# A change to a kernel

A Trainium2 kernel in raw Bass. Each change is traced through the code before it is run; then its result is given, and at the end why.

## The inputs

From the reference program:

~~~python
D_MODEL = 1024
BATCH = 1
SEQ = 256
DEPTH = 2
CHUNK = 64
Q_BLOCK = 128
MLA_HEADS = 8
MLA_NOPE = 64
MLA_ROPE = 32
MLA_V = 64
Q_LORA = 384
KV_LORA = 256
ROPE_THETA = 10000.0
SB_HEADS = 8
SB_DIM = 64
C_HEADS = 16
C_DIM = 64
LEFT_CHUNKS = 8
BAND = (LEFT_CHUNKS + 1) * CHUNK
REL_CLIP = 256
D_FF = -(-8 * D_MODEL // (3 * 256)) * 256
EVEN_IN = Q_LORA + KV_LORA + MLA_ROPE + 3 * SB_HEADS * SB_DIM
MIX_EVEN = MLA_HEADS * MLA_V + SB_HEADS * SB_DIM
MIX_ODD = C_HEADS * C_DIM
N_EVEN = (DEPTH + 1) // 2
N_ODD = DEPTH // 2
RMS_EPS = 1e-6
DEPTH_2 = 1
HEAD_DIM = 64
W_BR = D_MODEL // 2
N_BRANCH = 3
H_A = W_BR // HEAD_DIM
MOBA_BLOCK = 256
MOBA_TOPK = 3
MOBA_QCHUNK = 32
DIL_PAIRS = ((128, 1), (512, 4), (2048, 16))
N_DIL = len(DIL_PAIRS)
H_B = W_BR // HEAD_DIM
DIL_QCHUNK = 64
H_C = W_BR // HEAD_DIM
KV_C = 2
SWA_WINDOW = 128
N_BUCKETS = 32
REL_MAX_DIST = 2048
H_TOT = H_A + N_DIL * H_B + H_C
OFF_A = 0
OFF_B = H_A
OFF_C = H_A + N_DIL * H_B
EPS = 1e-6
def setup_inputs(seed=0):
    out = dict(first_inputs(seed))
    for name, value in second_inputs(seed + 1).items():
        if name != "x":
            out[name + "_2"] = value
    return out
def setup_inputs(seed=0):
    import zlib
    import numpy as np
    out = dict(_drawn_inputs(seed))
    spreads = {}
    factors = {'ev_g_cq': 8.0,
     'ev_g_ckv': 6.355,
     'od_rel_bias': 4.66,
     'ln_g_2': 8.0,
     'qk_g_2': 8.0,
     'sinks_2': 189.834,
     'rel_bias_2': 2.863}
    for name, (base, spread) in spreads.items():
        noise = np.random.default_rng([zlib.crc32(name.encode()), seed]).standard_normal(out[name].shape)
        drawn = base * np.exp(spread * noise) if base else spread * noise
        out[name] = __import__('jax').numpy.asarray(drawn.astype(out[name].dtype))
    for name, factor in factors.items():
        out[name] = (out[name] * factor).astype(out[name].dtype)
    return out
~~~

## The kernel

This version passes the check below. Parts that the changes do not touch are left out, as marked.

~~~python
import math
from contextlib import ExitStack
import numpy as np
import concourse.bass as bass
from concourse import mybir
P = 128
TB = 2
S = TB * P
D = 1024
KT = D // P
FF = 2816
FT = 256
# ... lines 13 to 15 left out
HD = 64
# ... lines 17 to 22 left out
STICK_TOP = 30.0 * HD ** 0.5
# ... lines 24 to 37 left out
        self.bank = 0
# ... lines 39 to 43 left out
def build_program(nc, x, w_in0, w_uq, w_ukv, w_out0, w_qkv, rel_band, w_out1, w_gate, w_up, w_down, g_final,
# ... lines 45 to 52 left out
    with ctx:
        def sb(name, shape, dt=f32):
            return ctx.enter_context(nc.sbuf_tensor(name, shape, dt))
        def sem(name):
            return ctx.enter_context(nc.semaphore(name))
        h = sb("h", [P, TB, D])
        uT_hi = sb("uT_hi", [P, KT, S], f32r)
        uT_lo = sb("uT_lo", [P, KT, S], f32r)
        oT_hi = sb("oT_hi", [P, KT, S], f32r)
        oT_lo = sb("oT_lo", [P, KT, S], f32r)
# ... lines 63 to 69 left out
        prT = sb("prT", [P, 2, 2, 384])
# ... lines 71 to 73 left out
        ident = sb("ident", [P, P])
# ... lines 75 to 124 left out
        acc = [ctx.enter_context(nc.psum_tensor(f"acc{i}", [P, 512], f32)) for i in range(4)]
        pair_ps = ctx.enter_context(nc.psum_tensor("pair_ps", [P, 2, 512], f32))
        turn_ps = ctx.enter_context(nc.psum_tensor("turn_ps", [P, 2, 512], f32))
        qkT_ps, out_ps = acc[2], acc[3][:, :]
        turn_banks = [turn_ps[:, 0, :], turn_ps[:, 1, :]]
        pair_banks = [pair_ps[:, 0, :], pair_ps[:, 1, :]]
        acc_banks = [acc[0][:, :], acc[1][:, :]]
        stream_banks = {norm: pair_banks + ([acc[0][:, :], acc[2][:, :]] if norm in (FFN0, FFN1) else turn_banks)
# ... lines 133 to 135 left out
        side_banks = [acc[2][:, :], acc[3][:, :]]
        mla_banks = [pair_banks[0], pair_banks[1], side_banks[0], pair_banks[0], pair_banks[1],
                     turn_banks[0], turn_banks[1], turn_banks[0]]
        mla_probs = [logit[:, t, :, :] for t in range(3)] + [keeps[0]]
        def probs_of(kind, t):
# ... lines 141 to 148 stand in the diff
        first_full = sem("first_full")
        second_full = sem("second_full")
        first_hi = sem("first_hi")
# ... lines 152 to 162 left out
        turned = sem("turned")
# ... lines 164 to 178 left out
        logit_read = sem("logit_read")
# ... lines 180 to 183 left out
        prT_act = sem("prT_act")
        prT_dve = sem("prT_dve")
        normed = sem("normed")
        out_done = sem("out_done")
        out_hi = sem("out_hi")
        out_read = sem("out_read")
# ... lines 190 to 217 left out
        def since(e, s, v):
            if isinstance(v, int) and v <= 0:
                return
            e.wait_ge(s, v)
# ... lines 222 to 227 left out
        def _(sp):
# ... lines 229 to 271 left out
            def unit_in_halves(kt0):
                v = view(4, 512)
                for k0, full in ((0, (first_full, second_full)[n.slot]), (2, raw_full[n.slot])):
                    for i in range(2):
                        sp.dma_start(v[:, k0:k0 + 2, 256 * i:256 * i + 256],
                                     rows(w_in0, kt0 + k0, 2, bass.ds(672 + 512 * i, 256))).then_inc(full, 16)
# ... lines 278 to 321 left out
        def _(pool):
# ... lines 323 to 336 left out
            pool.dma_start(class_rows[:, P - 1:S - 1], thin[16:32, :]).then_inc(rel_stored, 16)
# ... lines 338 to 352 left out
            for g in range(2, 4):
                pool.wait_ge(unit_used, FFN_UNITS[1] + 2 + 7 * g)
                pool.dma_start(bias[:, g, :, 0:P], bass.AP(class_rows.tensor, 8 * (g - 2) * (S - 1),
                                                           [[1, P], [S - 1, 8], [1, P]])).then_inc(bias_full[g], 16)
# ... lines 357 to 374 left out
        def _(pe):
# ... lines 376 to 379 left out
            mm, transpose = nc.tensor.matmul, nc.tensor.transpose
# ... lines 381 to 416 left out
            def unit_in_halves(kt0, between=None):
                count = kt0 // 4 + 1
                for k0, ready in ((0, first_lo), (2, lo_done)):
# ... lines 420 to 423 left out
                    for blk in range(TB):
                        last = kt0 + k0 == 6
# ... lines 426 to 455 left out
            def turn(tile, nkt, banks):
                for k in range(nkt):
# ... lines 458 to 460 left out
                    if k % 2 or k == nkt - 1:
                        done.then_inc(turned, 1)
                        n.bank = n.bank + 1
            def turn_part(norm, blk, part):
                for kt in range(4 * part, 4 * part + 4):
                    c0 = (kt % 2) * S + blk * P
                    done = transpose(stream_banks[norm][kt // 2][:, c0:c0 + P], h[:, blk, P * kt:P * kt + P], ident[:, :])
                    if blk == 1 and kt % 2:
                        done.then_inc(turned, 1)
# ... lines 470 to 483 left out
            def closing_unit(kt0, ahead=0, norm=None):
# ... lines 485 to 515 left out
                n.fresh = n.bank
                n.bank = n.bank + 4
                n.h = added + 4
            def turn_tokens(t, bank):
                for i in range(4):
                    src = qkv[:, i // 2, i % 2, P * (t % 4):P * (t % 4) + P]
                    done = transpose(bank[:, P * i:P * i + P], src, ident[:, :])
                done.then_inc(qkT_done, 1)
                n.turn = n.turn + 1
            def turn_heads(tile, t, bank):
                for i in range(4):
                    done = transpose(bank[0:MLA_QK, P * i:P * i + P], tile[:, i % 2, 2 * t + i // 2, :], ident[:, :])
                done.then_inc(qkT_done, 1)
# ... lines 529 to 557 stand in the diff
                    c0 = P + HD * (t % 4 // 2)
                    return window_kvs[:, blk, c0:c0 + HD]
                return qkv[:, 2, blk, c0:c0 + HD]
            def values(kind, t, pair0):
# ... lines 562 to 569 stand in the diff
                        v = v_mla[:, blk, c0:c0 + HD] if kind == "mla" else value_columns(t, blk, c0)
                        if kind == "classes":
                            done = mm(bank[HD * j:HD * j + HD, P * blk:P * blk + P], v,
                                      prT[:, t % 2, j, P * blk:P * blk + P], start=True, stop=True, skip_group_check=True)
                            continue
                        done = mm(bank[HD * j:HD * j + HD, P * blk:S], v,
                                  prT[:, t % 2, j, S * blk:S * blk + S - P * blk],
                                  start=blk == 0, stop=blk == 1, skip_group_check=True)
                done.then_inc(out_done, 1)
            def turn_outputs(t, pair0, turn0, outs):
                pe.wait_ge(out_copied, pair0 + (t + 1) - 16)
                pe.wait_ge(out_read, pair0 + t)
                pe.wait_ge(qkT_read, turn0 + 4)
                for blk in range(TB):
                    done = transpose(qkT_ps[:, P * blk:P * blk + P], outs[t % 2][:, P * blk:P * blk + P], ident[:, :])
# ... lines 585 to 599 left out
            def project_and_attend(widths, kind, qk, copied, outs=head_outs, closing=None, classes=False):
# ... lines 601 to 603 left out
                for width in widths:
                    for k0 in (0, 4):
                        def between(blk, s=s):
                            if s == 0 and blk == 1:
                                group_ready(qk, copied)
                                pe.wait_ge(out_read, pair0)
# ... lines 610 to 634 left out
            def halves(x_hi, x_lo, kts, width, first, last, between):
                def run(blk):
                    for step in between[blk]:
                        step()
                chunk_unit(x_hi, x_lo, kts, width, first, last, run)
            def chunk_of(width, *between):
                for i, k0 in enumerate((0, 4)):
                    halves(uT_hi, uT_lo, range(k0, k0 + 4), width, k0 == 0, k0 == 4, between[2 * i:2 * i + 2])
# ... lines 643 to 654 left out
            def band_mixer():
                pair0, turn0, copied = n.pair, n.turn, 2 * n.chunk
                def turned(t, after):
                    def run():
                        pe.wait_ge(acc_read, copied + after)
                        since(pe, qkT_read, turn0 + t)
                        turn_tokens(t, qkT_ps[:, :])
                    return run
                def logs(t):
                    return lambda: logits("band", t, pair0, turn0)
                def probs(t):
                    return lambda: turn_probs("band", t, pair0)
                def vals(t):
                    def run():
                        pe.wait_ge(acc_read, copied + (6 if t < 4 else 12))
                        values("band", t, pair0)
# ... lines 671 to 697 stand in the diff
                n.pair = pair0 + 8
                pe.wait_ge(out_read, n.pair)
                closing_unit(6, 3, FFN1)
            def first_mixer():
                def distances():
                    pe.wait_ge(tables, 32)
                    pe.wait_ge(gains_full, 32)
                    mm(acc[2][0:40, 0:REL], tabT[:, :], onehot[:, :], start=True, stop=True).then_inc(tab_done, 1)
                def stick_turns(t0, copied):
                    def run():
                        pe.wait_ge(acc_read, copied)
                        if t0 == 0:
                            pe.wait_ge(rel_ready, 1)
                        else:
                            pe.wait_ge(turned_lo, n.bank)
                        for j in range(2):
                            turn_tokens(t0 + j, side_banks[j])
                    return run
                def sb_logits(t):
                    return lambda: logits("sb", t, 0, 0)
                def sb_probs(t):
                    return lambda: turn_probs("sb", t, 0)
                def sb_values(t):
                    def run():
                        pe.wait_ge(acc_read, 10)
                        values("sb", t, 0)
                    return run
                def turn_cq():
# ... lines 726 to 728 left out
                def turn_ckv():
# ... lines 730 to 732 left out
                def turn_queries(t):
                    def run():
                        if t < 2:
                            pe.wait_ge(qk_ready, 1)
                            pe.wait_ge(logit_read, 4)
                        turn_mla(q_mla, t, t)
                    return run
# ... lines 740 to 748 left out
                def out_piece(i, blk, halves=(0, 1), first=False, last=False):
                    return output_piece(order[i], i, blk, halves, first, last)
                none = ()
# ... lines 752 to 768 stand in the diff
                pe.wait_ge(lo_done, n.unit + 1)
                pe.wait_ge(out_read, 4)
# ... lines 771 to 773 left out
                logits("mla", 0, 4, 8)
# ... lines 775 to 777 left out
                logits("mla", 1, 4, 8)
                out_piece(1, 0, (0,))
                turn_keys(3)
                logits("mla", 2, 4, 8)
# ... lines 782 to 788 left out
                pe.wait_ge(logit_read, 8)
# ... lines 790 to 792 left out
                pe.wait_ge(out_read, 6)
# ... lines 794 to 800 left out
                pe.wait_ge(out_read, 8)
# ... lines 802 to 862 left out
            for g in range(3):
                project_and_attend((512, 512, 512), ("last", "last", "classes")[g], g * 2 + 3, g * 6 + 36,
                                   classes=g > 0)
# ... lines 866 to 871 left out
            def turn_full():
                pe.wait_ge(logit_read, n.pair + 4)
# ... lines 874 to 878 left out
            for i in range(3):
                if i:
                    turn_branch(i, turn_banks)
                for half in range(2):
# ... lines 883 to 885 left out
                    if step == 1:
                        pe.wait_ge(out_read, n.pair)
                    pe.wait_ge(turned_lo, n.bank)
# ... lines 889 to 894 left out
            pe.wait_ge(turned_lo, n.bank)
# ... lines 896 to 901 left out
            pe.wait_ge(turned_lo, n.bank)
# ... lines 903 to 905 left out
        def _(act):
# ... lines 907 to 910 left out
            act.dma_start(ident[:, :], identity).then_inc(ident_full, 16)
# ... lines 912 to 920 left out
            def round_unit(ahead=2, width=UNIT):
# ... lines 922 to 924 left out
                activation(w_hi[:, slot, 0:width], w_raw[:, slot, 0:width], ACT.Copy).then_inc(hi_done, 1)
            def raw_target(n, ahead):
                return n.raw_base + ((n.raw_local + ahead) // RING + 1) * 32
            def slot_step(width=UNIT, ahead_exists=True):
                if ahead_exists:
                    round_unit(2, width)
                n.next_unit()
                n.raw_local += 1
# ... lines 933 to 936 left out
            def split_banks(dst, kt0, nkt, banks, norm=None):
                for k0 in range(0, nkt, 2):
                    m = min(2, nkt - k0)
                    act.wait_ge(turned, n.bank + 1)
# ... lines 941 to 950 left out
            def root_of(sums, ln, y, count):
                link(activation(ln, sums, ACT.Ln, bias=eps[:, 0:1], scale=1.0 / count))
                activation(y, ln, ACT.Exp, scale=-0.5).then_inc(root, 1)
# ... lines 954 to 994 left out
            def copy_pair(t):
                bank = qk_banks[t]
                act.wait_ge(qkT_done, n.turn + 1)
                activation(qkT[:, t, 0:S], bank[:, 0:S], ACT.Copy, scale=g_now[:, 0:1])
                activation(qkT[:, t, S:2 * S], bank[:, S:2 * S], ACT.Copy,
                           scale=g_now[:, 1:2]).then_inc(qkT_read, 1)
                n.turn = n.turn + 1
            def keep_odds(t):
                odds, keep = logit[:, t % 3, :, :], keeps[t % 2]
                act.wait_ge(logit_read, t + 1)
                link(activation(odds, odds, ACT.Exp, scale=HD ** -0.5))
                since(act, prob_done, t - 1)
                link(activation(keep, odds, ACT.Ln, bias=1.0))
                activation(keep, keep, ACT.Exp, scale=-1.0).then_inc(keep_done, 1)
            def exponentiate(kind, t, pair0, head0):
                act.wait_ge(max_done, pair0 + (t + 1) - 4)
                pr = probs_of(kind, t)
                for blk in range(TB):
                    cols = block_cols(kind, blk)
                    for j in range(2):
                        head = slice(2 * (t % 4) + j, 2 * (t % 4) + j + 1)
# ... lines 1016 to 1028 stand in the diff
                if 2 <= s:
                    copy_probs(s - 2, pair0, kind)
            def project(chunks, early=0):
# ... lines 1032 to 1042 left out
            def project_and_attend(chunks, kind, head0=0, gains=None, prefetch=(UNIT,) * 6, after={}, outs=head_outs, late=(),
                                   classes=False):
                pair0 = n.pair
                n.classes = classes
                def copy_outputs(t):
                    act.wait_ge(out_done, pair0 + (t + 1))
# ... lines 1049 to 1051 left out
                    activation(dst, src, ACT.Copy).then_inc(out_copied, 1)
# ... lines 1053 to 1083 left out
            def heads_copy(half):
                def run(blk):
                    dst = qkv[:, 0:2, blk, 256 * half:256 * half + 256]
                    copy_part(blk, [(dst, acc[blk][:, :].rearrange("p (i c) -> p i c", i=2), ACT.Copy,
                                     scale_of(blk))])
                return run
            def v_copy(blk):
                copy_part(blk, [(qkv[:, 2, blk, :], acc[blk][:, :], ACT.Copy, scale_of(blk))])
            def turned_copy(dst, bank):
                act.wait_ge(qkT_done, n.turn + 1)
                activation(dst, bank[0:dst.shape[0], :], ACT.Copy).then_inc(qkT_read, 1)
                n.turn = n.turn + 1
            def band_mixer():
                pair0 = n.pair
                def turned(t):
                    turned_copy(qkT[:, t % 4, :], qkT_ps[:, :])
# ... lines 1100 to 1108 stand in the diff
                copy(0)
                copy(1)
                slot_step()
                turned(0)
                slot_step()
# ... lines 1114 to 1124 stand in the diff
                v_copy(0)
# ... lines 1126 to 1154 stand in the diff
                v_copy(0)
# ... lines 1156 to 1171 stand in the diff
                def cq_copy(blk):
                    copy_part(blk, [(cq[:, blk, :], acc[blk][:, 0:384], ACT.Copy, scale_of(blk))])
                def ckv_copy(blk):
                    copy_part(blk, [(ckv[:, blk, :], acc[blk][:, 0:256], ACT.Copy, scale_of(blk)),
                                    (k_rot[:, blk, :], acc[blk][:, 256:288], ACT.Copy, scale_of(blk))])
                def uq_copy(i):
                    def run(blk):
                        copy_part(blk, [(q_mla[:, blk, 4 * i:4 * i + 4, :].rearrange("p n c -> p (n c)"),
                                         acc[blk][:, 0:384], ACT.Copy, scale_of(blk))])
                    return run
                def ukv_copy(i):
                    def run(blk):
                        src = acc[blk][:, :].rearrange("p (n c) -> p n c", c=128)
                        copy_part(blk, [(k_mla[:, blk, 4 * i:4 * i + 4, 0:HD], src[:, :, 0:HD], ACT.Copy, scale_of(blk)),
                                        (v_mla[:, blk, 256 * i:256 * i + 256].rearrange("p (n c) -> p n c", c=HD),
# ... lines 1187 to 1199 left out
                copy = heads_copy(0)
                copy(0)
                copy(1)
# ... lines 1203 to 1210 left out
                mean_squares(CQ, cq, 384)
                keep_odds(1)
                slot_step(1152)
# ... lines 1214 to 1223 stand in the diff
                ckv_copy(0)
                keep_odds(2)
                ckv_copy(1)
# ... lines 1227 to 1231 left out
                split_banks(uT_hi, 0, 2, side_banks, CKV)
                v_copy(0)
                v_copy(1)
                act.wait_ge(rel_stored, 16 * 3)
                scaled_by(CQ)
# ... lines 1237 to 1263 stand in the diff
                mla_copy(4)
                slot_step()
                mla_copy(5)
                exponentiate("mla", 0, 4, 0)
# ... lines 1268 to 1284 stand in the diff
            def copy_qkv(i, banks=acc[0:2]):
                def done():
                    if i < 2:
                        since(act, qkT_done, n.turn)
                    else:
                        since(act, out_done, n.used)
                    copy_chunk(plain(lambda blk: qkv[:, i, blk, :], banks=banks))
                return done
            def head_norm(i):
                since(act, summed, n.sums)
# ... lines 1295 to 1321 left out
            def swiglu():
                n0, b0 = n.written, n.bank
                def gate(c):
# ... lines 1325 to 1330 left out
                    activation(hid_e, hid_e, ACT.Exp, scale=-1.0).then_inc(gate_exp, 1)
                def split_hidden(c, kt=0):
                    act.wait_ge(turned, b0 + c + 1)
# ... lines 1334 to 1358 left out
            def half_of(unit, half):
# ... lines 1360 to 1362 left out
                activation(w_hi[:, unit, c], w_raw[:, unit, c], ACT.Copy).then_inc(hi_done if half else first_hi, 1)
# ... lines 1364 to 1417 left out
            def sigmoid():
                act.wait_ge(acc_read, n.chunk * 2)
                link(activation(square[:, :, :], square[:, :, :], ACT.Ln, bias=1.0))
                activation(square[:, :, :], square[:, :, :], ACT.Exp, scale=-1.0).then_inc(gate_exp, 1)
# ... lines 1422 to 1431 left out
            def factors(i, lo, hi):
                def run():
                    act.wait_ge(comb_d, i + 1)
                    activation(comb[:, lo:hi, :, :], comb[:, lo:hi, :, :], ACT.Exp).then_inc(comb_a, 1)
                return run
            def gate_exponentials(step):
                since(act, swish_done, 3) if step == 0 else act.wait_ge(gated, step)
# ... lines 1439 to 1465 left out
        def _(dve):
# ... lines 1467 to 1474 left out
            def split_unit(ahead=2, width=UNIT):
                slot = (n.slot + ahead) % RING
                dve.wait_ge(hi_done, n.unit + (ahead + 1))
                v.tensor_tensor(w_lo[:, slot, 0:width], w_raw[:, slot, 0:width],
                                w_hi[:, slot, 0:width].bitcast(f32), ALU.subtract).then_inc(lo_done, 1)
            def slot_step(width=UNIT, ahead_exists=True):
                if ahead_exists:
                    split_unit(2, width)
                n.next_unit()
            def split_banks(hi, lo, kt0, nkt, banks, norm=None):
                for k0 in range(0, nkt, 2):
                    m = min(2, nkt - k0)
                    dve.wait_ge(turned_hi, n.bank + 1)
# ... lines 1488 to 1522 left out
            def add_quarter(i, unit=0):
# ... lines 1524 to 1530 left out
                v.tensor_tensor(h[:, blk, c], acc[2 * blk + half][:, :], h[:, blk, c], ALU.add).then_inc(h_ready, 1)
            def change_stream(norm):
# ... lines 1533 to 1537 left out
                split_banks(uT_hi, uT_lo, 2, 2, banks[1:], norm)
                slot_step()
                split_banks(uT_hi, uT_lo, 4, 4, banks[2:], norm)
# ... lines 1541 to 1543 left out
            def maxima(kind, t, pair0, head0, bias_of):
                pr = probs_of(kind, t)
                dve.wait_ge(logit_done, pair0 + (t + 1))
                since(dve, prT_done, pair0 + max(t - 2, 0) if kind != "mla" else pair0)
                if kind == "classes":
                    class_maxima(t, pr[:, :, 0:S].rearrange("p j (b c) -> p j b c", b=TB), pair0, bias_of)
                    return
# ... lines 1551 to 1557 stand in the diff
                for blk in range(TB):
                    done = v.tensor_reduce(negmax8[:, blk, 2 * (t % 4):2 * (t % 4) + 2], pr[:, :, key_cols(blk)[0]],
                                           op=ALU.max, axis=AX.X, negate=True)
                done.then_inc(max_done, 1)
# ... lines 1562 to 1568 stand in the diff
                v.tensor_reduce(negmax8[:, :, 2 * t:2 * t + 2].rearrange("p b j -> p j b"), pr, op=ALU.max, axis=AX.X,
                                negate=True).then_inc(max_done, 1)
            def stick_odds(t):
                pr = logit[:, t % 3, :, :]
                dve.wait_ge(logit_done, t + 1)
# ... lines 1574 to 1580 stand in the diff
            def stick_left(t):
                dve.wait_ge(keep_done, t + 1)
                for blk in range(TB):
                    cols = key_cols(blk)[0]
                    width = cols.stop - cols.start
                    for j in range(2):
                        done = v.tensor_tensor_scan(sticks[t % 2][:, j, cols][:, ::-1], keeps[t % 2][:, j, cols][:, ::-1],
                                                    ones[:, 0:width], 1.0, ALU.mult, ALU.mult)
                link(done)
# ... lines 1590 to 1599 stand in the diff
                for blk in range(TB):
                    for j in range(2):
                        pr = probs_of(kind, t)[:, j, key_cols(blk)[0]]
                        done = v.tensor_scalar_mul(pr, pr, rtotal[:, t % 2, blk, j:j + 1])
                done.then_inc(normed, 1)
            def outputs(kind, t, pair0, kt0):
# ... lines 1606 to 1611 stand in the diff
                v.tensor_scalar_mul(heads[:, :, bass.ds(head0 + 2 * t, 2), :], o, 1.0).then_inc(out_read, 1)
                if t == 3:
# ... lines 1614 to 1622 left out
            def attention_step(kind, s, pair0, head0, bias_of):
                if s < 4:
                    maxima(kind, s, pair0, head0, bias_of)
                if 1 <= s < 5:
                    copy_probs(s - 1, pair0, kind)
            def band_mixer():
                pair0 = n.pair
                def table(t, cols):
                    return bias[:, 2 + t // 4, 2 * (t % 4):2 * (t % 4) + 2, back(cols)]
                def tops(t):
                    maxima("band", t, pair0, None, table)
# ... lines 1634 to 1642 stand in the diff
                tops(0)
                tops(1)
# ... lines 1645 to 1673 stand in the diff
                norm(6)
                slot_step()
                norm(7)
# ... lines 1677 to 1687 stand in the diff
                for s in range(6):
                    if s >= early:
                        slot_step()
# ... lines 1691 to 1694 left out
            def project_and_attend(units, kind, head0=0, bias_of=None, done={}, prefetch=(UNIT,) * 6, after_unit={}, late=(), closing={}, last=True):
# ... lines 1696 to 1735 left out
            def first_mixer():
# ... lines 1737 to 1744 left out
                def query_turns():
                    dve.wait_ge(acc_read, 14)
                    x = q_mla[:, :, :, HD:MLA_QK]
# ... lines 1748 to 1752 left out
                v.tensor_tensor(rel_f, acc[2][0:40, 0:REL], dist_m, ALU.add).then_inc(rel_ready, 1)
                dve.wait_ge(rel_ready, 1)
                v.tensor_copy(thin, rel_f[:, P - 1:REL:2]).then_inc(thinned, 1)
                dve.wait_ge(consts, CONSTS)
# ... lines 1757 to 1778 stand in the diff
                stick_weights(3)
                split_banks(uT_hi, uT_lo, 0, 2, side_banks, CKV)
                slot_step(1152)
                latent_scales()
# ... lines 1783 to 1798 stand in the diff
                maxima("mla", 0, 4, 0, mask)
                maxima("mla", 1, 4, 0, mask)
# ... lines 1801 to 1816 stand in the diff
                n.pair = 8
                n.qk = 1
            def swiglu(norm):
                n0, b0, e0 = n.handed, n.bank, n.exps
                def gate(c):
                    dve.wait_ge(gate_exp, e0 + c + 1)
                    step_ps = turn_ps if isinstance(c, int) and c == 0 else pair_ps
# ... lines 1824 to 1829 left out
                    since(dve, turned, b0 + c)
                    v.tensor_tensor(hid, up_ps, hid_g, ALU.mult).then_inc(u_ready, 1)
                def split_hidden(c, kt=0):
                    dve.wait_ge(turned_hi, b0 + c + 1)
                    lo, hi = [t[:, kt:kt + 2, :].rearrange("p k t -> p (k t)") for t in (oT_lo, oT_hi)]
                    v.tensor_tensor(lo, turn_ps[:, 0, :], hi.bitcast(f32), ALU.subtract).then_inc(turned_lo, 1)
# ... lines 1836 to 1905 left out
            def swish_gate(i):
                n.exps += 1
                dve.wait_ge(gate_exp, n.exps)
                v.tensor_tensor(swish[:, i, :, :], swish[:, i, :, :], square[:, :, :], ALU.mult)\
                    .then_inc(swish_done, 1)
            def window_keys():
# ... lines 1912 to 1920 left out
                scale = stat[:, 2, 0:4].rearrange("p (b n) -> p b n", b=TB)
# ... lines 1922 to 1996 left out
            for i in range(3):
                if i:
                    split_banks(oT_hi, oT_lo, 4 * (i % 2), 4, turn_banks)
                for half in range(2):
# ... lines 2001 to 2012 left out
                    dve.wait_ge(gate_exp, n.exps)
# ... lines 2014 to 2075 left out
~~~

## The check

Each version is built for the chip and then run in the instruction-level simulator with its race detector on. The run must end, and the outputs must be finite and agree with the reference within bounds. A version can fail by a data race, a semaphore race, a deadlock, NaN or inf, wrong values, a read of memory that it has not written, or a refusal by the build. The simulator fills memory that was never written with NaN and refuses most reads of bytes that still belong to an earlier tile. The race detector takes semaphore waits and drains, with what follows from them, as order. Queue order serves between TensorE's matmuls and transposes, except in the row-tile case below; on another engine it does not order a compute instruction's write after an earlier compute instruction's read, whatever the distance. It also counts as data races, when nothing orders them, two engines on one PSUM bank and 32-partition quadrant, reads included; two matmuls from different row tiles of one tiling mode into one bank and quadrant; and two Pool instructions in which different Q7 cores both read or both write the same 16 partitions, the cores being counted from each operand's start partition. A wait on an engine's compute instruction covers its earlier compute instructions. Most reads of SBUF or PSUM bytes last written under another tensor's name are refused, padding included.

## Change 1, to the kernel above

~~~diff
--- before.py
+++ after.py
@@ -141,8 +141,18 @@
             return mla_probs[t] if kind == "mla" else logit[:, t % 3, :, :]
         def branch_banks(i, half):
             return acc[2:4] if (i, half) != (0, 0) else acc[0:2]
+        def logit_tile(kind, t):
+            return turn_ps if kind in ("sb", "band") and t % 2 else pair_ps
+        def prob_tile(kind, t):
+            return pair_ps if (kind, t) == ("band", 5) else turn_ps
         def out_bank(kind, t):
-            return pair_banks[t % 2] if kind == "mla" or (kind == "band" and t > 3) else out_ps
+            if kind in ("sb", "band"):
+                return two_outs(t - t % 2)[:, S * (t % 2):S * (t % 2) + S]
+            return pair_banks[t % 2] if kind == "mla" else out_ps
+        def two_outs(t):
+            return acc[3][:, :] if t < 4 else pair_banks[t // 2 - 2]
+        copied_ahead = {"band": {3: 1, 5: 4, 7: 5}, "sb": {3: 2}}
+        read_ahead = {"band": {0: 2, 1: 4, 4: 6, 5: 7, 6: 8}, "sb": {0: 2, 2: 4}}
         x_loaded = [sem(f"x_loaded{i}") for i in range(TB)]
         ident_full = sem("ident_full")
         gains_full = sem("gains_full")
@@ -529,29 +539,39 @@
                 n.turn = n.turn + 1
             def logits(kind, t, pair0, turn0):
                 pe.wait_ge(qkT_read, turn0 + (t + 1))
-                since(pe, logit_read, pair0 + t)
+                if kind in copied_ahead:
+                    if t % 2 == 0:
+                        since(pe, logit_read, pair0 + t - 1)
+                    if t in copied_ahead[kind]:
+                        pe.wait_ge(prT_act, pair0 + copied_ahead[kind][t])
+                        pe.wait_ge(prT_dve, pair0 + copied_ahead[kind][t])
+                else:
+                    since(pe, logit_read, pair0 + t)
                 for j in range(2):
                     if kind == "mla":
                         q, k = [tile[0:MLA_QK, t, S * j:S * j + S] for tile in (qkT, kT_mla)]
                     else:
                         q, k = [qkT[HD * j:HD * j + HD, t % 4, S * i:S * i + S] for i in range(2)]
-                    mm(pair_ps[:, j, 0:128], q[:, 0:128], k[:, 0:128], start=True, stop=True)
+                    mm(logit_tile(kind, t)[:, j, 0:128], q[:, 0:128], k[:, 0:128], start=True, stop=True)
                     if kind == "classes":
-                        done = mm(pair_ps[:, j, 128:256], q[:, 128:256], k[:, 128:256], start=True, stop=True)
+                        done = mm(logit_tile(kind, t)[:, j, 128:256], q[:, 128:256], k[:, 128:256], start=True, stop=True)
                     else:
-                        done = mm(pair_ps[:, j, 128:384], q[:, 128:256], k, start=True, stop=True)
+                        done = mm(logit_tile(kind, t)[:, j, 128:384], q[:, 128:256], k, start=True, stop=True)
                 done.then_inc(logit_done, 1)
             def turn_probs(kind, t, pair0):
                 if kind == "mla" or kind == "band":
                     pe.wait_ge(normed, pair0 + (t + 1) - 4)
                 else:
                     pe.wait_ge(prob_done, pair0 + (t + 1))
-                since(pe, prT_act, pair0 + t)
-                since(pe, prT_dve, pair0 + t)
+                if kind in read_ahead and t in read_ahead[kind]:
+                    pe.wait_ge(logit_read, pair0 + read_ahead[kind][t])
+                else:
+                    since(pe, prT_act, pair0 + t)
+                    since(pe, prT_dve, pair0 + t)
                 for j in range(2):
                     for i in range(prob_width(kind) // P):
-                        done = transpose(turn_ps[:, j, P * i:P * i + P], probs_of(kind, t)[:, j, P * i:P * i + P],
-                                         ident[:, :])
+                        done = transpose(prob_tile(kind, t)[:, j, P * i:P * i + P],
+                                         probs_of(kind, t)[:, j, P * i:P * i + P], ident[:, :])
                 done.then_inc(prT_done, 1)
             def value_columns(t, blk, c0):
                 if n.window:
@@ -562,8 +582,10 @@
                 pe.wait_ge(prT_act, pair0 + (t + 1))
                 pe.wait_ge(prT_dve, pair0 + (t + 1))
                 bank = out_bank(kind, t)
-                if kind != "last" and kind != "classes":
-                    since(pe, out_read, pair0 + t if bank is out_ps else pair0 + t - 1)
+                if kind == "mla":
+                    since(pe, out_read, pair0 + t - 1)
+                elif kind in read_ahead and t < 4:
+                    since(pe, out_read, pair0 + t - t % 2)
                 for blk in range(TB):
                     for j in range(2):
                         c0 = P * (t % 4) + HD * j
@@ -671,27 +693,27 @@
                     return run
                 none = ()
                 chunk_of(512, none, none, none, none)
-                chunk_of(512, none, (turned(0, 2),), (turned(1, 2),), (logs(0),))
-                chunk_of(512, (logs(1),), (turned(2, 4),), (turned(3, 4), probs(0)), (logs(2),))
-                chunk_of(512, (logs(3), probs(1)), (vals(0),), (probs(2), vals(1)), (probs(3), vals(2)))
-                chunk_of(512, none, (turned(4, 8), vals(3)), (turned(5, 8),), (logs(4),))
-                chunk_of(512, (logs(5),), (turned(6, 10),), (turned(7, 10), probs(4)), (logs(6),))
-                logs(7)()
+                chunk_of(512, none, (turned(0, 2),), (turned(1, 2),), (logs(0), logs(1)))
+                chunk_of(512, none, (turned(2, 4),), (turned(3, 4), probs(0)), (logs(2), logs(3)))
+                chunk_of(512, none, (probs(1),), (vals(0), vals(1)), (probs(2),))
+                chunk_of(512, (probs(3),), (turned(4, 8),), (turned(5, 8),), (logs(4), logs(5), vals(2), vals(3)))
+                chunk_of(512, none, (turned(6, 10),), (turned(7, 10), probs(4)), (logs(6), logs(7)))
                 probs(5)()
                 pe.wait_ge(out_read, pair0 + 4)
                 pe.wait_ge(qkT_read, turn0 + 8)
                 pe.wait_ge(lo_done, n.unit + 1)
                 output_piece(0, 0, 1, first=True)
-                pe.wait_ge(logit_read, pair0 + 8)
+                pe.wait_ge(prT_act, pair0 + 6)
+                pe.wait_ge(prT_dve, pair0 + 6)
                 vals(4)()
+                vals(5)()
                 probs(6)()
                 output_piece(0, 0, 0, first=True).then_inc(unit_used, 1)
-                vals(5)()
                 probs(7)()
                 output_piece(2, 1, 0)
                 vals(6)()
+                vals(7)()
                 output_piece(2, 1, 1).then_inc(unit_used, 1)
-                vals(7)()
                 pe.wait_ge(out_read, pair0 + 6)
                 output_piece(4, 2, 0)
                 output_piece(4, 2, 1).then_inc(unit_used, 1)
@@ -752,17 +774,17 @@
                 unit_in_halves(0)
                 unit_in_halves(4, distances)
                 n.chunk = n.chunk + 1
-                chunk_of(384, none, (stick_turns(0, 2),), (sb_logits(0),), none)
-                chunk_of(512, (sb_logits(1),), none, (turn_cq,), (sb_probs(0),))
-                chunk_of(288, (sb_probs(1),), (stick_turns(2, 6),), none, (sb_logits(2),))
-                chunk_of(512, none, (sb_logits(3),), (turn_ckv,), none)
+                chunk_of(384, none, (stick_turns(0, 2),), (sb_logits(0), sb_logits(1)), none)
+                chunk_of(512, none, none, (turn_cq,), (sb_probs(0),))
+                chunk_of(288, (sb_probs(1),), (stick_turns(2, 6),), none, (sb_logits(2), sb_logits(3)))
+                chunk_of(512, none, none, (turn_ckv,), none)
                 pe.wait_ge(turned_lo, n.bank - 1)
-                halves(oT_hi, oT_lo, range(3), 384, True, True, (none, (sb_values(0),)))
-                halves(oT_hi, oT_lo, range(3), 384, True, True, ((sb_probs(2),), (sb_values(1),)))
+                halves(oT_hi, oT_lo, range(3), 384, True, True, (none, (sb_values(0), sb_values(1))))
+                halves(oT_hi, oT_lo, range(3), 384, True, True, ((sb_probs(2),), none))
                 pe.wait_ge(turned_lo, n.bank)
-                halves(uT_hi, uT_lo, range(2), 512, True, True, (none, (sb_probs(3), sb_values(2))))
+                halves(uT_hi, uT_lo, range(2), 512, True, True, ((sb_probs(3),), none))
                 halves(uT_hi, uT_lo, range(2), 512, True, True,
-                       (none, (turn_queries(0), turn_queries(1), sb_values(3))))
+                       ((sb_values(2), sb_values(3)), (turn_queries(0), turn_queries(1))))
                 turn_queries(2)()
                 turn_queries(3)()
                 turn_keys(0)
@@ -1016,13 +1038,17 @@
                         done = activation(pr[:, j, cols], pr[:, j, cols], ACT.Exp,
                                           bias=negmax8[:, blk, head], accum_out=total8[:, blk, head])
                 done.then_inc(prob_done, 1)
-            def copy_probs(t, pair0, kind=None):
+            def copy_probs(t, pair0, kind):
                 act.wait_ge(prT_done, pair0 + (t + 1))
                 width = prob_width(kind)
-                activation(prT[:, t % 2, 0, 0:width], turn_ps[:, 0, 0:width], ACT.Copy).then_inc(prT_act, 1)
+                activation(prT[:, t % 2, 0, 0:width], prob_tile(kind, t)[:, 0, 0:width], ACT.Copy).then_inc(prT_act, 1)
             def round_outputs(kind, t, pair0, kt0):
                 act.wait_ge(out_done, pair0 + (t + 1))
                 activation(oT_hi[:, kt0 + t, :], out_bank(kind, t)[:, 0:S], ACT.Copy).then_inc(out_hi, 1)
+            def round_two(kind, t, pair0, kt0):
+                act.wait_ge(out_done, pair0 + (t + 2))
+                activation(oT_hi[:, kt0 + t:kt0 + t + 2, :].rearrange("p k t -> p (k t)"), two_outs(t), ACT.Copy)\
+                    .then_inc(out_hi, 2)
             def attention_step(kind, s, pair0, head0):
                 if 1 <= s < 5:
                     exponentiate(kind, s - 1, pair0, head0)
@@ -1100,9 +1126,9 @@
                 def exps(t):
                     exponentiate("band", t, pair0, 0)
                 def probs(t):
-                    copy_probs(t, pair0)
+                    copy_probs(t, pair0, "band")
                 def outs(t):
-                    round_outputs("band", t, pair0, 0)
+                    round_two("band", t, pair0, 0)
                 slot_step()
                 slot_step()
                 copy = heads_copy(0)
@@ -1114,11 +1140,11 @@
                 turned(1)
                 copy = heads_copy(1)
                 copy(0)
+                exps(0)
                 copy(1)
-                exps(0)
-                slot_step()
+                slot_step()
+                exps(1)
                 turned(2)
-                exps(1)
                 slot_step()
                 turned(3)
                 probs(0)
@@ -1126,29 +1152,27 @@
                 exps(2)
                 v_copy(1)
                 slot_step()
+                exps(3)
                 probs(1)
+                slot_step()
+                copy = heads_copy(0)
                 outs(0)
-                exps(3)
-                slot_step()
+                copy(0)
                 probs(2)
-                outs(1)
-                copy = heads_copy(0)
-                copy(0)
+                copy(1)
                 probs(3)
-                outs(2)
-                copy(1)
                 slot_step()
                 turned(4)
-                outs(3)
                 slot_step()
                 turned(5)
                 copy = heads_copy(1)
                 copy(0)
+                exps(4)
+                outs(2)
                 copy(1)
-                exps(4)
-                slot_step()
+                slot_step()
+                exps(5)
                 turned(6)
-                exps(5)
                 slot_step()
                 turned(7)
                 probs(4)
@@ -1156,16 +1180,14 @@
                 exps(6)
                 v_copy(1)
                 probs(5)
-                slot_step()
                 exps(7)
+                slot_step()
                 outs(4)
                 probs(6)
                 slot_step()
-                outs(5)
                 probs(7)
+                slot_step()
                 outs(6)
-                slot_step()
-                outs(7)
                 n.pair = pair0 + 8
                 slot_step()
             def first_mixer():
@@ -1214,10 +1236,10 @@
                 split_banks(oT_hi, 0, 3, side_banks, CQ)
                 copy = heads_copy(1)
                 copy(0)
-                copy_probs(0, 0)
+                copy_probs(0, 0, "sb")
                 copy(1)
                 slot_step()
-                copy_probs(1, 0)
+                copy_probs(1, 0, "sb")
                 for t in range(2, 4):
                     turned_copy(qkT[:, t, :], side_banks[t - 2])
                 slot_step()
@@ -1237,27 +1259,25 @@
                 slot_step(1024)
                 copy = uq_copy(0)
                 copy(0)
-                round_outputs("sb", 0, 0, 4)
                 copy(1)
                 slot_step(1024)
-                copy_probs(2, 0)
+                round_two("sb", 0, 0, 4)
+                copy_probs(2, 0, "sb")
                 copy = uq_copy(1)
                 copy(0)
-                round_outputs("sb", 1, 0, 4)
                 copy(1)
                 n.norm = CKV
                 slot_step()
+                copy_probs(3, 0, "sb")
                 copy = ukv_copy(0)
                 copy(0)
-                copy_probs(3, 0)
-                round_outputs("sb", 2, 0, 4)
                 copy(1)
                 slot_step()
+                round_two("sb", 2, 0, 4)
                 copy = ukv_copy(1)
                 copy(0)
                 mla_copy(0)
                 mla_copy(1)
-                round_outputs("sb", 3, 0, 4)
                 mla_copy(2)
                 copy(1)
                 mla_copy(3)
@@ -1268,17 +1288,17 @@
                 mla_copy(6)
                 mla_copy(7)
                 exponentiate("mla", 1, 4, 0)
-                copy_probs(0, 4)
+                copy_probs(0, 4, "mla")
                 exponentiate("mla", 2, 4, 0)
-                copy_probs(1, 4)
+                copy_probs(1, 4, "mla")
                 exponentiate("mla", 3, 4, 0)
                 round_outputs("mla", 0, 4, 0)
                 round_outputs("mla", 1, 4, 0)
-                copy_probs(2, 4)
+                copy_probs(2, 4, "mla")
                 slot_step()
                 slot_step()
                 round_outputs("mla", 2, 4, 0)
-                copy_probs(3, 4)
+                copy_probs(3, 4, "mla")
                 round_outputs("mla", 3, 4, 0)
                 n.pair = 8
                 slot_step()
@@ -1551,7 +1571,8 @@
                 scale = (MLA_QK if kind == "mla" else HD) ** -0.5
                 for blk in range(TB):
                     cols, mask_cols = key_cols(blk)
-                    done = v.scalar_tensor_tensor(pr[:, :, cols][:, :, ::-1], pair_ps[:, :, cols][:, :, ::-1], scale,
+                    done = v.scalar_tensor_tensor(pr[:, :, cols][:, :, ::-1],
+                                                  logit_tile(kind, t)[:, :, cols][:, :, ::-1], scale,
                                                   bias_of(t, mask_cols), ALU.mult, ALU.add)
                 done.then_inc(logit_read, 1)
                 dve.wait_ge(logit_read, pair0 + (t + 1))
@@ -1562,7 +1583,8 @@
             def class_maxima(t, pr, pair0, bias_of):
                 for blk in range(TB):
                     cols = block_cols("classes", blk)
-                    done = v.scalar_tensor_tensor(pr[:, :, blk, ::-1], pair_ps[:, :, cols][:, :, ::-1], HD ** -0.5,
+                    done = v.scalar_tensor_tensor(pr[:, :, blk, ::-1],
+                                                  logit_tile("classes", t)[:, :, cols][:, :, ::-1], HD ** -0.5,
                                                   bias_of(t), ALU.mult, ALU.add)
                 done.then_inc(logit_read, 1)
                 dve.wait_ge(logit_read, pair0 + (t + 1))
@@ -1574,7 +1596,7 @@
                 since(dve, prT_done, t - 2)
                 for blk in range(TB):
                     cols, mask_cols = key_cols(blk)
-                    done = v.scalar_tensor_tensor(pr[:, :, cols], pair_ps[:, :, cols], STICK_TOP,
+                    done = v.scalar_tensor_tensor(pr[:, :, cols], logit_tile("sb", t)[:, :, cols], STICK_TOP,
                                                   m_strict[:, mask_cols].unsqueeze(1).broadcast_to(
                                                       [P, 2, mask_cols.stop - mask_cols.start]), ALU.min, ALU.add)
                 done.then_inc(logit_read, 1)
@@ -1590,10 +1612,10 @@
             def stick_weights(t):
                 pr = logit[:, t % 3, :, :]
                 v.tensor_tensor(pr, pr, sticks[t % 2], ALU.mult).then_inc(prob_done, 1)
-            def copy_probs(t, pair0, kind=None):
+            def copy_probs(t, pair0, kind):
                 dve.wait_ge(prT_done, pair0 + (t + 1))
                 width = prob_width(kind)
-                v.tensor_copy(prT[:, t % 2, 1, 0:width], turn_ps[:, 1, 0:width]).then_inc(prT_dve, 1)
+                v.tensor_copy(prT[:, t % 2, 1, 0:width], prob_tile(kind, t)[:, 1, 0:width]).then_inc(prT_dve, 1)
             def normalise(kind, t, pair0):
                 dve.wait_ge(prob_done, pair0 + (t + 1))
                 link(v.reciprocal(rtotal[:, t % 2, :, :], total8[:, :, 2 * (t % 4):2 * (t % 4) + 2]))
@@ -1606,6 +1628,10 @@
                 dve.wait_ge(out_hi, pair0 + (t + 1))
                 v.tensor_tensor(oT_lo[:, kt0 + t, :], out_bank(kind, t)[:, 0:S],
                                 oT_hi[:, kt0 + t, :].bitcast(f32), ALU.subtract).then_inc(out_read, 1)
+            def two_outputs(kind, t, pair0, kt0):
+                dve.wait_ge(out_hi, pair0 + (t + 2))
+                lo, hi = [x[:, kt0 + t:kt0 + t + 2, :].rearrange("p k t -> p (k t)") for x in (oT_lo, oT_hi)]
+                v.tensor_tensor(lo, two_outs(t), hi.bitcast(f32), ALU.subtract).then_inc(out_read, 2)
             def token_outputs(t, pair0, head0):
                 dve.wait_ge(out_turned, pair0 + (t + 1) - 16)
                 o = qkT_ps[:, 0:S].rearrange("p (b n d) -> p b n d", b=TB, n=2)
@@ -1634,9 +1660,9 @@
                 def norm(t):
                     normalise("band", t, pair0)
                 def probs(t):
-                    copy_probs(t, pair0)
+                    copy_probs(t, pair0, "band")
                 def outs(t):
-                    outputs("band", t, pair0, 0)
+                    two_outputs("band", t, pair0, 0)
                 for _ in range(4):
                     slot_step()
                 dve.wait_ge(band_ready, 1)
@@ -1645,29 +1671,28 @@
                 norm(0)
                 slot_step()
                 norm(1)
+                slot_step()
                 probs(0)
-                slot_step()
                 tops(2)
                 tops(3)
+                norm(2)
+                slot_step()
                 probs(1)
-                norm(2)
+                norm(3)
                 slot_step()
                 outs(0)
-                norm(3)
                 probs(2)
                 slot_step()
-                outs(1)
                 probs(3)
+                slot_step()
+                tops(4)
+                tops(5)
+                norm(4)
                 outs(2)
                 slot_step()
-                outs(3)
-                slot_step()
-                tops(4)
-                norm(4)
-                slot_step()
-                tops(5)
                 norm(5)
                 probs(4)
+                slot_step()
                 tops(6)
                 tops(7)
                 probs(5)
@@ -1677,11 +1702,9 @@
                 outs(4)
                 probs(6)
                 slot_step()
-                outs(5)
                 probs(7)
+                slot_step()
                 outs(6)
-                slot_step()
-                outs(7)
                 slot_step()
                 n.pair = pair0 + 8
             def project(done, after_unit={}, early=0):
@@ -1757,22 +1780,22 @@
                 dve.wait_ge(eps_set, 2)
                 slot_step()
                 stick_odds(0)
+                stick_odds(1)
                 slot_step()
                 stick_left(0)
                 stick_weights(0)
-                stick_odds(1)
                 slot_step(1152)
                 stick_left(1)
                 stick_weights(1)
                 slot_step(1152)
                 split_banks(oT_hi, oT_lo, 0, 3, side_banks, CQ)
-                copy_probs(0, 0)
-                copy_probs(1, 0)
+                copy_probs(0, 0, "sb")
+                copy_probs(1, 0, "sb")
                 slot_step()
                 stick_odds(2)
+                stick_odds(3)
                 slot_step()
                 stick_left(2)
-                stick_odds(3)
                 stick_weights(2)
                 slot_step(1152)
                 stick_left(3)
@@ -1783,16 +1806,14 @@
                 dve.wait_ge(rel_stored, 16 * 3)
                 key_turns()
                 slot_step(1024)
-                outputs("sb", 0, 0, 4)
-                copy_probs(2, 0)
+                two_outputs("sb", 0, 0, 4)
+                copy_probs(2, 0, "sb")
                 slot_step(1024)
-                outputs("sb", 1, 0, 4)
                 query_turns()
-                slot_step()
-                copy_probs(3, 0)
-                outputs("sb", 2, 0, 4)
-                slot_step()
-                outputs("sb", 3, 0, 4)
+                copy_probs(3, 0, "sb")
+                slot_step()
+                two_outputs("sb", 2, 0, 4)
+                slot_step()
                 slot_step()
                 mask = lambda t, cols: m_chunk[:, back(cols)].unsqueeze(1).broadcast_to(
                     [P, 2, cols.stop - cols.start])
@@ -1801,16 +1822,16 @@
                 normalise("mla", 0, 4)
                 maxima("mla", 2, 4, 0, mask)
                 normalise("mla", 1, 4)
-                copy_probs(0, 4)
+                copy_probs(0, 4, "mla")
                 maxima("mla", 3, 4, 0, mask)
-                copy_probs(1, 4)
+                copy_probs(1, 4, "mla")
                 normalise("mla", 2, 4)
                 outputs("mla", 0, 4, 0)
                 outputs("mla", 1, 4, 0)
-                copy_probs(2, 4)
+                copy_probs(2, 4, "mla")
                 normalise("mla", 3, 4)
                 slot_step()
-                copy_probs(3, 4)
+                copy_probs(3, 4, "mla")
                 outputs("mla", 2, 4, 0)
                 outputs("mla", 3, 4, 0)
                 slot_step()
~~~

### Trace

1. Hunks in order.
- Helpers: `logit_tile` puts odd sb/band logits in `turn_ps`. `prob_tile` puts band t=5 in `pair_ps`. `two_outs` pairs heads in acc[3] (t<4) or in one pair bank. New wait tables.
- PE `logits`, `turn_probs`, `values`: waits on `logit_read`, `prT_act`, `prT_dve`, `out_read`.
- PE band and first-mixer schedules reordered.
- ACT: `copy_probs` takes a kind; `round_two` does `out_hi` += 2; band and first-mixer reordered.
- DVE: maxima and odds read `logit_tile`; `two_outputs` does `out_read` += 2; band and first-mixer reordered.

2. Band, `turn_ps` by relative counts. PE order is L0 L1 | P0 L2 L3 | P1 V0 V1 P2 | P3 L4 L5 V2 V3 | P4 L6 L7 | P5 V4 V5 P6 P7 V6 V7.
- P0 overwrites L1: `read_ahead` 0:2 waits for two reads. Right.
- L3 overwrites P0: `copied_ahead` 3:1 on both copy semaphores.
- P1 overwrites L3: logit_read 4.
- P2 and P3 wait for copies 2 and 3.
- L5 overwrites P3: copies 4. P4 overwrites L5: reads 6. L7 overwrites P4: copies 5. P6 overwrites L7: reads 8. P7 waits for copies 7.
Every overwrite from P0 on has its reader named.

3. Band, `pair_ps`. Even L(t) waits `logit_read` ≥ pair0+t-1, which is exactly the read of L(t-2). L0's wait falls to pair0-1, but chunk units consuming `uT` separate it from MLA's reads. P5 goes here and waits for reads 7, so L6 is read. V4 and V5 enter pair bank 0 after `pe.wait_ge(prT_act, pair0 + 6)` and its DVE twin, so both copies of P5 are finished. V6 and V7 enter bank 1, whose P5 half was the DVE's copy, also covered. Closing turns come after out_read 8.

4. acc[3] pairing. V1 writes columns 256:512 with `start=blk == 0`, while V0's result lies in 0:256 of the same bank. Does the start flag destroy V0? The Trainium skill (PSUM) says `first_mm` clears bits over the bank and not data, and V0's group has already ended. ACT waits out_done pair0+t+2, so it never reads the bank while V1 writes it. The DVE waits out_hi pair0+t+2, after ACT. V2 and V3 wait out_read pair0+2. No collision, and V0 survives.

5. SBUF reuse.
- `prT[t%2]`: copy(t) follows prT_done of P(t). PE has V0 and V1 before P2, V1 before P3, V2 before P4, V3 before P5, V4 before P6, V5 before P7. The wait on P(t) covers earlier PE work.
- `logit[t%3]`: tops(3) waits prT_done 1, tops(7) waits 5, so P4, the last reader of tile 1, is complete.
- `rtotal[t%2]` is a same-engine write after read. norm(2) waits prob_done 3; that exps waited for tops(2), issued after norm(0). The chain repeats: tops(4) after norm(2), tops(5) after norm(3), tops(7) after norm(5).
- `negmax8` and `total8`: tops(4) follows norm(0), which waited for exps(0).
- `qkv` V part: the second v_copy needs chunk 6, after V2 and V3.

6. Band deadlock question. Band units are 0 to 15. ACT and DVE each still issue 16 `slot_step()`s (DVE 4+12). Step i prepares unit i+2. RING is left out; a ring of 3 is the tight case, so ACT step i needs unit i-1 used.
- Early: PE in unit 3 runs L0 and L1, needing ACT's turned(0) and turned(1), both before the second heads copy. exps(0) ahead of copy(1) needs only L0, whose between-step needs no later copy.
- Unit 5: L3 needs ACT probs(0), which precedes `v_copy(0)`, and DVE probs(0), behind step 5, which needs unit 4 only.
- Unit 6: P1 needs four reads; tops(3) precedes DVE probs(1). ACT's exps(3) before probs(1) needs only tops(3).
- Unit 8: P3 needs prT_dve 3 after DVE outs(0); ACT's outs(0) needs V1 in unit 7. ACT's probs(3) precedes its step 8, and P3 needs only step 7.
- Unit 9: L5 needs DVE probs(3), behind step 8, which needs unit 7 only. tops(4) is behind step 9, needing unit 8. ACT exps(4) and outs(2) before copy(1) need L4 and V3, both issued in this between-step.
- Unit 11: L7 needs probs(4) on both engines; DVE's comes after norm(5), which needs exps(5), before ACT's turned(6).
No cycle so far.

7. Band tail. Before V4, copies 6 are wanted: ACT probs(5) after v_copy(1); DVE probs(5) after tops(7), whose prT_done 5 is met. P6 needs norm(6), from exps(6), already issued. P7 needs copies 7: ACT step 12 (unit 11), outs(4) after V5, then probs(6). V7 needs copies 8: both engines pass step 13, which needs unit 12, released by `output_piece(0, 0, 0, first=True).then_inc(unit_used, 1)` before P7. Unit 13 is released after V7; step 14 then precedes outs(6), and PE waits out_read 8 after that. Closes.

8. First mixer, PSUM. L1 enters `turn_ps` after the stream's turns were consumed by complete chunks. P0 waits reads 2; P1 copies 1; L3 copies 2; P2 reads 4; P3 copies 3; L2 waits read 1. V0 and V1 use acc[3] after `turned_lo` n.bank-1; V2 and V3 wait out_read 2. MLA's query turns into pair banks wait logit_read 4; later key turns in `turn_ps` follow V3's waits for copies 4.

9. First mixer, waits and reuse. odds(1) before left(0) needs L1, which needs the second turned copy. That ACT line is left out; the parallel loop for t=2,3 copies both together, but this copy stays unseen. odds(3) waits prT_done 1. left(2) reuses `sticks[0]`: keep_odds(2) waited prob_done 1, so weights(0) finished. DVE probs(3) now precedes the step preparing unit 14; P3 sits in unit 12, so needs no such step. DVE `query_turns` waits acc_read 14; ACT reaches it after probs(2), for which PE needs nothing from query_turns. ACT round_two(2) waits V3 in unit 13's first between-step; V3 needs copies 4 and out_read 2, already due. Closes on printed lines.

10. Counts and legality. `out_read` and `out_hi` rise by 2, and each new wait lands on an even total: 2, 4, then pair0+2, 4, 6, 8. The Trainium skill's overview lists compute semaphores as incremented by 1; is 2 refused? It gives no build check. This remains a small risk. Each `two_outputs` has one PSUM input and one SBUF input, shape [P,512] in one bank. The merged `p k t` slice is contiguous and its output is 4-byte SBUF data. `copy_probs` kinds match the `prob_width(kind)` used by PE.

11. Weighing. The riskiest new access is P5 in `pair_ps` beside L6 and then V4; reads 7 and copies 6 close it. Next is the longer wait chain around L5 and L7, closed in step 6. Residual risk lies in the increment of 2 and in unseen slot or turned-copy lines. The forecast is that the version passes.

Verdict before the run: it passes the check (chance of passing: 86 in 100).

### Result

The version deadlocked.

~~~text
DeadlockException: Deadlock detected!
simulate(): machine quiescent with 51 timeline(s) still parked — deadlock:
  core 0 I-2256: parked on SemWait { wait: SyncWait { sync_type: semaphore, id: 122, ant_name: Some("turned_lo"), wait_mode: sem_ge_imm, wait_value: Some(28), wait_reg: None }, receive_overhead_ns: 29 }
  core 0 I-2274: parked on Devic
~~~

## Trying a fix

One queue waits for `turned_lo` to reach 28; the message is cut before it shows the others. By the printed lines 28 is likely the second bank of FFN1's `change_stream`: 4 + 2 + 1, then 4, 11, 4, make 26 before the band's closing turns. Step 6 miscounted. The DVE's `band_mixer` had 4 + 7 + 1 + 3 = 15 `slot_step()` calls, a sixteenth standing in `change_stream`; the change raises the 7 to 8. The DVE thus enters `change_stream` one unit ahead, and likely waits for a unit whose slot PE frees only after `turned_lo` 28. A repair can restore 15. Dropping the last call, after `outs(6)`, leaves every earlier preparation where the new schedule has it.

~~~diff
--- before.py
+++ after.py
@@ -1706,5 +1706,4 @@
                 slot_step()
                 outs(6)
-                slot_step()
                 n.pair = pair0 + 8
             def project(done, after_unit={}, early=0):
~~~

The DVE again enters `change_stream` after 15 band steps, the sixteenth following the split of the second bank. The fifteenth, before `outs(6)`, needs the ACT's fifteenth, which precedes the ACT's own `outs(6)` and at a ring of 3 needs only unit 13, released after `vals(7)` without `out_read` 8. The first mixer's counts are unchanged on both engines. The remaining risk is a race in the new PSUM order that the deadlock hid, and left-out lines. Chance of passing: 85 in 100.

The patched version passed the check.

The run confirms that the surplus DVE step was the fault and that the reordered PSUM schedule passes once it is gone. It does not confirm the ring size or the DVE's wait for such a unit, which the try guessed from left-out lines; the patched version was not run on a chip. If 28 is the count of the second bank, the DVE did not stop at the `slot_step()` printed in `change_stream`, because that call follows the split of that bank; neither the message nor the printed lines show which wait stopped it. The patch cures the fault, adds no wait and gives up no part of the change.

## Why change 1 failed

The surplus call raises the DVE's own unit count by one: each `slot_step()` ends in `n.next_unit()`, and later waits on other engines are computed from that count. Before the change, the old list's total kept the step inside `change_stream` on its own unit. A chip would likely hang as well (not run): the Trainium skill's page on debugging hangs lists unsatisfiable semaphore waits as a cause.

The trace in hindsight. Step 6 failed: "ACT and DVE each still issue 16 `slot_step()`s (DVE 4+12)". Sixteen is the new DVE total; the word "still" assumed the old total was the same, and equality with ACT was taken as the invariant. Summing the removed and added lines would have shown otherwise. The DVE's middle hunk adds four and removes three, and the tail hunk adds one and removes one, so the net is plus one. The ACT hunks balance. No step of the trace visited `change_stream`, whose own printed `slot_step()` warns that the two engines' totals inside the mixer need not agree.

Step 6's "No cycle so far" and step 7's "Closes" tested only waits inside the mixer, so the shifted unit number carried into the next stage was missed. Step 10's doubt about increments of 2 is settled for this check by the patched version, which keeps them. Step 11's forecast falls with step 6.

To carry over. When a schedule is reordered and each call advances an engine's own unit count, by which it waits on other engines, count the calls per engine in the old and new text separately, and require each engine's own total to stay the same or the next stage to account for the difference.
